# A change to a kernel

A Trainium2 kernel in raw Bass. Each change is traced through the code before it is run; then its result is given, and at the end why.

## The inputs

From the reference program:

~~~python
D_MODEL = 1024
BATCH = 1
SEQ = 256
DEPTH = 2
CHUNK = 64
N_A = DEPTH // 2
N_B = DEPTH - N_A
N_DENSE = (DEPTH + 1) // 2
N_MOE = DEPTH // 2
CONV_WIDTH = 31
HEAD_DIM = 64
N_HEADS = D_MODEL // HEAD_DIM
N_KV_HEADS = 4
GROUP = N_HEADS // N_KV_HEADS
WINDOW_CHUNKS = 2
NUM_BUCKETS = 32
MAX_DISTANCE = 128
D_FF = 2816
N_EXPERTS = 8
TOP_K = 2
D_FF_EXPERT = 3584
EPS = 1e-6
kernel_name = "yoco_conformer_swa_sink_moe"
_drawn_inputs = setup_inputs
def setup_inputs(seed: int = 0) -> dict:
    key = jax.random.key(seed)
    ks = jax.random.split(key, 32)
    f32 = jnp.float32
    def nrm(k, shape, fan_in):
        return jax.random.normal(k, shape, f32) * (fan_in ** -0.5)
    def gain(k, shape):
        return jnp.ones(shape, f32) + 0.01 * jax.random.normal(k, shape, f32)
    def small(k, shape, scale=0.01):
        return scale * jax.random.normal(k, shape, f32)
    D = D_MODEL
    return {
        "x": jax.random.normal(ks[0], (BATCH, SEQ, D), f32),
        "norm_mix_g": gain(ks[1], (DEPTH, D)),
        "norm_ffn_g": gain(ks[2], (DEPTH, D)),
        "conv_pw1_w": nrm(ks[3], (N_A, D, 2 * D), D),
        "conv_pw1_b": small(ks[4], (N_A, 2 * D)),
        "conv_dw_w": nrm(ks[5], (N_A, CONV_WIDTH, D), CONV_WIDTH),
        "conv_dw_b": small(ks[6], (N_A, D)),
        "conv_ln_g": gain(ks[7], (N_A, D)),
        "conv_ln_b": small(ks[8], (N_A, D)),
        "conv_pw2_w": nrm(ks[9], (N_A, D, D), D),
        "conv_pw2_b": small(ks[10], (N_A, D)),
        "kv_norm_g": gain(ks[11], (D,)),
        "w_k": nrm(ks[12], (D, N_KV_HEADS * HEAD_DIM), D),
        "w_v": nrm(ks[13], (D, N_KV_HEADS * HEAD_DIM), D),
        "w_q": nrm(ks[14], (N_B, D, N_HEADS * HEAD_DIM), D),
        "attn_sinks": small(ks[15], (N_B, N_HEADS), 0.5),
        "w_o": nrm(ks[16], (N_B, N_HEADS * HEAD_DIM, D), N_HEADS * HEAD_DIM),
        "rel_bias": small(ks[17], (NUM_BUCKETS, N_HEADS), 0.5),
        "ffd_w_gate": nrm(ks[18], (N_DENSE, D, D_FF), D),
        "ffd_w_up": nrm(ks[19], (N_DENSE, D, D_FF), D),
        "ffd_w_down": nrm(ks[20], (N_DENSE, D_FF, D), D_FF),
        "moe_router_w": nrm(ks[21], (N_MOE, D, N_EXPERTS), D),
        "moe_router_b": small(ks[22], (N_MOE, N_EXPERTS)),
        "moe_w_gate": nrm(ks[23], (N_MOE, N_EXPERTS, D, D_FF_EXPERT), D),
        "moe_w_up": nrm(ks[24], (N_MOE, N_EXPERTS, D, D_FF_EXPERT), D),
        "moe_w_down": nrm(ks[25], (N_MOE, N_EXPERTS, D_FF_EXPERT, D), D_FF_EXPERT),
        "final_norm_g": gain(ks[26], (D,)),
    }
def setup_inputs(seed=0):
    import zlib
    import numpy as np
    out = dict(_drawn_inputs(seed))
    spreads = {}
    factors = {'kv_norm_g': 8.0,
     'attn_sinks': 64.0,
     'final_norm_g': 31.468,
     'conv_ln_b': 2.895,
     'moe_router_b': 8.0}
    for name, (base, spread) in spreads.items():
        noise = np.random.default_rng([zlib.crc32(name.encode()), seed]).standard_normal(out[name].shape)
        drawn = base * np.exp(spread * noise) if base else spread * noise
        out[name] = __import__('jax').numpy.asarray(drawn.astype(out[name].dtype))
    for name, factor in factors.items():
        out[name] = (out[name] * factor).astype(out[name].dtype)
    return out
~~~

## The kernel

This version passes the check below. Parts that the changes do not touch are left out, as marked.

~~~python
import math
from contextlib import ExitStack
import numpy as np
import concourse.bass as bass
from concourse import mybir
P = 128
S = 256
D = 1024
TT = S // P
DC = D // P
HALF = 512
CONV = 31
# ... lines 13 to 42 left out
CV_MIX0, CV_MIX1, CV_FFN0, CV_FFN1, CV_KV, CV_PW1B, CV_DWB, CV_LNG, CV_LNB, CV_ROWS = (0, 8, 16, 24, 32, 40, 56, 64, 72,
# ... lines 44 to 51 left out
def spread(ap, dim, n):
    shape = list(ap.shape)
    shape[dim] = n
    return ap.broadcast_to(shape)
# ... lines 56 to 60 left out
def expert_units():
# ... lines 62 to 65 left out
    return [(kind, b, part) for kind, b in order for part in range(2)]
# ... lines 67 to 76 left out
def trunk(nc, x, norm_mix_g, norm_ffn_g, conv_pw1_w, conv_pw1_b, conv_dw_w, conv_dw_b, conv_ln_g,
# ... lines 78 to 81 left out
    with ctx:
        def sb(name, shape, dt=F32):
            return ctx.enter_context(nc.sbuf_tensor(name, shape, dt))
        def sem(name):
            return ctx.enter_context(nc.semaphore(name))
# ... lines 87 to 89 left out
        both = sb("both", [P, 2 * CHUNK + 2 * DC * S], F32R)
# ... lines 91 to 106 left out
        X = sb("X", [P, TT, D])
        R1 = sb("R1", [P, 2048])
        R2 = sb("R2", [P, DC * (S + CONV - 1)])
        R3 = sb("R3", [P, 3136])
        ident = sb("ident", [P, P])
        ones = sb("ones", [P, P])
        cv = sb("cv", [P, CV_ROWS])
# ... lines 114 to 131 left out
        PB = [ctx.enter_context(nc.psum_tensor(f"bank{b}", [P, HALF], F32)) for b in range(8)]
# ... lines 133 to 135 left out
        hT = R1[:, :].rearrange("p (k s) -> p k s", k=DC)
        hTb = both[:, CHUNK:CHUNK + 2 * DC * S].rearrange("p (k a s) -> p k a s", k=DC, a=2)
        hTh, hTl = hTb[:, :, 0, :], hTb[:, :, 1, :]
        upad = R2[:, :].rearrange("p (k s) -> p k s", k=DC)
        sq = R2[:, 0:2048].rearrange("p (k s) -> p k s", k=DC)
        dw = R3[:, 2816:3072].rearrange("p (k w) -> p k w", k=DC)
        rows = R3[:, 0:1024]
        pw2_bias = R3[:, 0:1024]
        cvrows = R3[0:CV_ROWS, 1024:1152]
        sig = R3[:, 1024:1536].rearrange("p (b s) -> p b s", b=2)
        vA = R3[:, 1536:1536 + DVE_CHUNKS * S].rearrange("p (k s) -> p k s", k=DVE_CHUNKS)
        vB = R1[:, 0:PE_CHUNKS * S].rearrange("p (k s) -> p k s", k=PE_CHUNKS)
        taps = prob[:, :, :, :, :].rearrange("p b t h k -> p (b t h) k")
        ln_std = R1[:, 1024:1280]
        ln_rstd = R1[:, 1280:1536]
        diag = R3[:, 2560:2816].rearrange("p (t c) -> p t c", t=TT)
        onehot = R3[0:BUCKETS, 1152:1152 + DELTAS]
        relb = R3[0:BUCKETS, 1344:1344 + HEADS]
        bias_rows = small[0:HEADS, 0:DELTAS]
        facth = ath[:, :, :].rearrange("p (c t) s -> p c (t s)", c=2)
        factl = atl[:, :, :].rearrange("p (c t) s -> p c (t s)", c=2)
        def fact_parts(i):
# ... lines 158 to 163 stand in the diff
        KTg = KT[:, CHUNK:].rearrange("p (j a s) -> p j a s", j=2, a=2)
        VB = R3[:, 1088:2112].rearrange("p (c d) -> p c d", c=4)
        probT = R1[:, :].rearrange("p (b t h q) -> p b t h q", b=2, t=TT, h=GROUP)
        softm = small[:, 0:192].rearrange("p (g v t h) -> p g v t h", g=KV_HEADS, v=6, t=TT)
        xgh = both[:, 2 * CHUNK + 2 * D:2 * CHUNK + 3 * D].rearrange("p (k s) -> p k s", k=DC)
# ... lines 169 to 172 left out
        act = R3[:, 0:512]
        iota = R3[:, 2816:3072]
        tri = R3[:, 2368:2496]
        iota_i = R3[:, 2112:2368].bitcast(I32)
# ... lines 177 to 207 left out
        stored = sem("stored")
        consts = sem("consts")
        cv_T = sem("cv_T")
        cv_ready = sem("cv_ready")
        squares = sem("squares")
# ... lines 213 to 219 stand in the diff
        glu_ready = sem("glu_ready")
        tap_act = sem("tap_act")
        tap_used = sem("tap_used")
        dwT = sem("dwT")
        v_ready = sem("v_ready")
# ... lines 225 to 232 left out
        x_upd = sem("x_upd")
# ... lines 234 to 236 left out
        fsum_ready = sem("fsum_ready")
# ... lines 238 to 293 left out
        h_high = sem("h_high")
        h_low = sem("h_low")
# ... lines 296 to 335 left out
        def tokens(ap, t):
            return ap[..., t * P:(t + 1) * P]
        def x_bank(t, half):
            return PB[2 * t + half]
        def xT_bank(k):
            return PB[4 + k // 2][:, (k % 2) * S:(k % 2 + 1) * S]
# ... lines 342 to 349 left out
        def _(sp):
# ... lines 351 to 357 left out
            for t in range(TT):
                sp.dma_start(X[:, t, :], x[0, t * P:(t + 1) * P, :]).then_inc(x_in[t], 16)
# ... lines 360 to 371 left out
            gate = ffd_w_gate[0].rearrange("(k p) f -> p k f", p=P)
            up = ffd_w_up[0].rearrange("(k p) f -> p k f", p=P)
            down = ffd_w_down[0].rearrange("(k p) f -> p k f", p=P)
            for n, (kind, i) in enumerate(dense_units()):
                if kind == "g":
                    load(U_FFD + n, gate[:, :, F_BLOCK * i:F_BLOCK * (i + 1)], 8)
                elif kind == "u":
# ... lines 379 to 392 left out
            def load_pass(i, e):
                for u, (kind, b, part) in enumerate(expert_units()):
# ... lines 395 to 414 left out
            sp.dma_start(gF, spread(final_norm_g.rearrange("(a d) -> a d", a=1), 0, P)).then_inc(gf_in, 16)
            for t in range(TT):
                for half in range(2):
                    cols = slice(half * HALF, (half + 1) * HALF)
                    sp.wait_ge(final_ready, 2 * t + half + 1)
                    sp.dma_start(out[0, t * P:(t + 1) * P, cols], X[:, t, cols]).then_inc(stored, 16)
            sp.wait_ge(stored, 16 * 2 * TT)
        @block.gpsimd
        def _(pool):
            pool.memset(ident[:, :], 0.0).then_inc(consts, 1)
            pool.memset(ones[:, :], 1.0 / D).then_inc(consts, 1)
            pool.memset(mhalf[:, :], -0.5).then_inc(consts, 1)
            pool.memset(eps[:, :], EPS).then_inc(consts, 1)
            pool.memset(upad[:, :, 0:CONV - 1], 0.0).then_inc(consts, 1)
            pool.wait_ge(consts, 5)
            pool.affine_select(out=ident[:, :], in_=ident[:, :], compare_op=ALU.not_equal, fill=1.0, base=0,
                               pattern=[[-1, P]], channel_multiplier=1).then_inc(consts, 1)
# ... lines 432 to 438 left out
            pool.dma_start(pw2_bias, spread(conv_pw2_b, 0, P)).then_inc(pw2b_in, 16)
            pool.dma_start(sinks[:, :], spread(attn_sinks, 0, P)).then_inc(late_in, 16)
            pool.dma_start(rb[:, :], spread(moe_router_b, 0, P)).then_inc(late_in, 16)
            pool.dma_start(rw[:, :, :], moe_router_w[0].rearrange("(k p) e -> p k e", p=P)).then_inc(router_in, 16)
            pool.dma_start(gB[:, :], spread(norm_ffn_g[1:2, :], 0, P)).then_inc(router_in, 16)
            pool.wait_ge(bias_row, 1)
            pool.dma_start(scratch, spread(small[0:HEADS, 0:DELTAS].rearrange("h (a d) -> h a d", a=1), 1, CHUNK))\
# ... lines 446 to 449 left out
            pool.memset(ones[:, :], 1.0).then_inc(consts, 1)
            for t in range(TT):
                root(2, t)
            pool.wait_ge(xT_done, 3 * 4)
            pool.iota(iota_i, pattern=[[1, S]], base=0, channel_multiplier=0).then_inc(consts, 1)
            pool.iota(slot_i[:, :], pattern=[[-P, 2]], base=0, channel_multiplier=1).then_inc(slot_count, 1)
            pool.memset(tri, 1.0).then_inc(consts, 1)
            pool.wait_ge(consts, 9)
            pool.affine_select(out=tri, in_=tri, compare_op=ALU.is_gt, fill=0.0, base=0,
                               pattern=[[1, P]], channel_multiplier=-1).then_inc(consts, 1)
# ... lines 460 to 475 left out
            for g in range(KV_HEADS):
                pool.wait_ge(rden_ready, g + 1)
                for t in range(TT):
                    pool.tensor_tensor(prob[:, g % 2, t], prob[:, g % 2, t],
                                       spread(softm[:, g, 5, t, :].rearrange("p (h a) -> p h a", a=1), 2, BAND),
                                       ALU.mult).then_inc(prob_ready, 1)
# ... lines 482 to 485 left out
            for t in range(TT):
                pool.wait_ge(x_upd, B_X + 2 * (t + 1))
                pool.tensor_tensor(hn[:, t, :], X[:, t, :], gB[:, :], ALU.mult).then_inc(hn_ready, 1)
                root(3, t)
            pool.wait_ge(gains_ready, 1)
            for t in range(TT):
                pool.tensor_scalar(first[:, t, :], first[:, t, :], g1[:, t:t + 1], None, ALU.mult)
                ins = pool.tensor_scalar(second[:, t, :], second[:, t, :], g2[:, t:t + 1], None, ALU.mult)
# ... lines 494 to 500 left out
            for t in range(TT):
                pool.tensor_scalar(hn[:, t, :], hn[:, t, :], rstd[:, 3, t:t + 1], None, ALU.mult).then_inc(hn_scaled, 1)
# ... lines 503 to 505 left out
            for t, part in enumerate((0, 1, 0)):
                pool.dma_start(sum_rows[t * P:(t + 1) * P, :], X[:, part, :]).then_inc(sums_begun, 16)
# ... lines 508 to 526 left out
            for t in range(TT):
                pool.dma_start(X[:, t, :], sum_rows[t * P:(t + 1) * P, :]).then_inc(x_back[t], 16)
# ... lines 529 to 531 left out
        def _(sa):
            vectors = [(CV_MIX0, norm_mix_g.rearrange("l (k p) -> (l k) p", p=P)),
                       (CV_FFN0, norm_ffn_g.rearrange("l (k p) -> (l k) p", p=P)),
# ... lines 535 to 541 left out
            def norm_square(n, t, junk):
                if n == 0:
                    sa.wait_ge(x_in[t], 16)
                else:
                    sa.wait_ge(x_upd, 4 * (n - 1) + 2 * (t + 1))
                sa.activation(junk[:, t * D:(t + 1) * D], X[:, t, :], ACT.Square,
                              accum_out=ss[:, n, t:t + 1]).then_inc(squares, 1)
            def norm_squares(n, junk):
                for t in range(TT):
                    norm_square(n, t, junk)
            def norm_out(n, dst, gain):
                for k in (0, 1, 4, 5):
                    sa.wait_ge(xT_done, 4 * n + k // 2 + 1)
                    sa.mul(dst[:, k, :], xT_bank(k), cv[:, gain + k:gain + k + 1]).then_inc(hT_act, 1)
            norm_squares(0, R1)
# ... lines 557 to 559 left out
            def make_taps(some):
                for m, (c, w) in some:
                    if m >= DIAGS:
                        sa.wait_ge(tap_used, m - DIAGS + 1)
                    sa.mul(taps[:, m % DIAGS, :], ident[:, :], dw[:, c, w:w + 1]).then_inc(tap_act, 1)
            for c in range(DC):
# ... lines 566 to 568 left out
                elif c == 4:
# ... lines 570 to 573 left out
                sa.activation(sig[:, c % 2, :], PB[2 + c // 2 % 2][:, (c % 2) * S:(c % 2 + 1) * S], ACT.Sigmoid,
                              bias=cv[:, CV_PW1B + DC + c:CV_PW1B + DC + c + 1]).then_inc(sig_ready, 1)
            def taps_to(c):
                return SHARED_TAPS + CONV * (c - DVE_CHUNKS)
            def conv_out(c):
                sa.wait_ge(tap_used, taps_to(c))
                sa.activation(v_chunk(c), PB[4 + c - DVE_CHUNKS][:, 0:S], ACT.Identity,
                              bias=cv[:, CV_DWB + c:CV_DWB + c + 1]).then_inc(v_act, 1)
# ... lines 582 to 589 left out
            for t in range(TT):
                for part, (lo, hi) in enumerate(((0, DVE_CHUNKS), (DVE_CHUNKS, DC))):
                    sa.wait_ge(vc_ready, 2 * t + part + 1)
                    sa.activation(tokens(sq[:, lo:hi, :], t), tokens(vA if part == 0 else vB, t),
# ... lines 594 to 599 left out
            for t in range(TT):
                for c in range(DC):
                    sa.wait_ge(vn_ready, 2 * t + (1 if c < DVE_CHUNKS else 2))
                    sa.activation(tokens(sq[:, c, :], t), tokens(v_chunk(c), t), ACT.Silu,
                                  bias=cv[:, CV_LNB + c:CV_LNB + c + 1],
                                  scale=cv[:, CV_LNG + c:CV_LNG + c + 1]).then_inc(s_ready, 1)
            def high_parts(n, later=0):
                for h in range(2):
                    if n >= U_MOE or half_no(n, h) >= SPLITS:
                        sa.wait_ge(halves_used, later * PASS_HALVES + (half_no(n, h) - SPLITS + 1))
                    if h == 0:
                        landed(sa, n, later)
                    sa.copy(wh[:, place(n, h), :], ring_half(n, h)).then_inc(wh_ready, 1)
            def norm_high(n, dst, gain):
# ... lines 614 to 619 stand in the diff
                sa.wait_ge(fact_ready, i + 1)
# ... lines 621 to 628 stand in the diff
                    sa.wait_ge(fact_ready, i - 1)
# ... lines 630 to 636 stand in the diff
                    sa.copy(frest[:, i % 2, 1, c, :], PB[6 + c][:, S:]).then_inc(frest_ready, 1)
                if 0 < i < FB - 1:
                    high_parts(dense_at["g", i + 1])
                fact_high(i)
                if i + 1 < FB:
                    high_parts(dense_at["u", i + 1])
            high_parts(dense_at["d", FB - 1])
            high_parts(U_KV)
            norm_squares(2, R1)
            norm_high(2, hTh, CV_KV)
# ... lines 647 to 653 stand in the diff
            for a in range(2):
                sa.copy(KTg[64 * a:64 * a + 64, :, 1, :],
                        PB[0][64:128, :].rearrange("p (j s) -> p j s", j=2)).then_inc(k_evicted, 1)
            sa.wait_ge(v_evicted, 3)
            sa.copy(VB[:, 1:4:2, :], PB[1][:, :].rearrange("p (c d) -> p c d", c=2)).then_inc(v_evicted, 1)
            high_parts(U_Q + 1)
            def queries(g):
                product_done(sa, U_Q + g)
                sa.mul(QT[:, 2 * g:2 * g + 2, :], q_bank(g)[:, :], HD ** -0.5).then_inc(q_ready, 1)
# ... lines 663 to 670 left out
            def probs_T(g):
                for t in range(TT):
                    sa.wait_ge(pT_done, TT * g + t + 1)
                    sa.copy(probT[:, g % 2, t], PB[own_bank(g) + t][:, :]).then_inc(pT_act, 1)
# ... lines 675 to 693 left out
            def router_in_T(t):
                sa.wait_ge(hrT_done, t + 1)
                sa.copy(tokens(hrT[:, 0:4, :], t), PB[4 + 2 * t][:, :].rearrange("p (k s) -> p k s", k=4))\
                    .then_inc(hrT_act, 1)
            def token_high(t):
                sa.wait_ge(hn_ready, t + 1)
                sa.wait_ge(rstd_ready, 3 * TT + t + 1)
                sa.mul(hnh[:, t, :], hn[:, t, :], rstd[:, 3, t:t + 1]).then_inc(hnh_ready, 1)
            norm_square(3, 0, R1)
            router_in_T(0)
            norm_square(3, 1, R1)
# ... lines 705 to 710 left out
            def take_rows():
                for half in range(2):
                    sa.wait_ge(rows_done, half + 1)
                    sa.copy(xg_rows[:, half * HALF:(half + 1) * HALF], PB[5 + half][:, :]).then_inc(rows_ready, 1)
            def take_xg(i):
                for q in range(2):
                    sa.wait_ge(gathered, 2 * i + q + 1)
                    sa.copy(xgh[:, 4 * q:4 * q + 4, :], PB[5 + q][:, :].rearrange("p (k s) -> p k s", k=4))\
                        .then_inc(xgh_ready, 1)
            def split_high(i, kind, b):
                for part in range(2):
                    high_parts(expert_at[kind, b, part], i)
# ... lines 723 to 725 left out
            def act_high(i, b):
                sa.wait_ge(actT_done, i * EB + (b + 1))
                sa.copy(ath[:, :, :], PB[2][:, :].rearrange("p (j s) -> p j s", j=4)).then_inc(ath_ready, 1)
            def expert_pass(i, last):
# ... lines 730 to 736 left out
                sa.copy(gate_now[:, :], slot_sums[:, 2:3]).then_inc(gate_moved, 1)
                if last:
                    sa.wait_ge(place_done, 1)
                    sa.copy(placeT[:, :], PB[7][:, 0:S]).then_inc(place_ready, 1)
# ... lines 741 to 754 left out
                for half in range(2):
                    cols = slice(half * HALF, (half + 1) * HALF)
                    if last:
                        sa.mul(yh[:, cols], PB[3 + half][:, :], gate_now[:, 0:1]).then_inc(y_high, 1)
                    else:
                        sa.mul(y_rows[:, cols], PB[3 + half][:, :], gate_now[:, 0:1]).then_inc(y_ready, 1)
# ... lines 761 to 772 left out
            for t in range(TT):
                sa.wait_ge(x_final, t + 1)
                sa.activation(R1[:, t * D:(t + 1) * D], X[:, t, :], ACT.Square,
                              accum_out=ss[:, 4, t:t + 1]).then_inc(squares, 1)
        @block.tensor
        def _(pe):
            used = [0]
            def consume(ins):
                used[0] += 1
                ins.then_inc(units_used, 1)
            def keep_busy(bank, n):
                for _ in range(n):
                    pe.matmul(PB[bank][:, 0:P], ident[:, :], ident[:, :], start=True, stop=True)
            pe.wait_ge(consts, 6)
# ... lines 787 to 792 stand in the diff
                    for k in range(DC):
                        mm = pe.matmul(xT_bank(k)[:, t * P:(t + 1) * P], X[:, t, k * P:(k + 1) * P], diag[:, t, :],
                                       start=True, stop=True)
                        if t == TT - 1 and k % 2:
                            mm.then_inc(xT_done, 1)
            def h_ready(n, k):
                pe.wait_ge(hT_dve if k // 2 % 2 else hT_act, 4 * n + k // 4 * 2 + k % 2 + 1)
            norm_T(0)
            pe.wait_ge(taps_in, 32)
            for c in range(DC):
                mm = pe.transpose(PB[3][:, 32 * c:32 * c + CONV], rows[32:32 + CONV, c * P:(c + 1) * P],
                                  ident[32:32 + CONV, 32:32 + CONV])
# ... lines 805 to 824 left out
            def add_to_mean(chunks):
                for c in chunks:
# ... lines 827 to 830 left out
                    mm = pe.matmul(PB[7][:, 0:S], ones[:, :], v_chunk(c), start=(c == 0), stop=(c == DC - 1))
# ... lines 832 to 844 left out
            keep_busy(1, 10)
            for t in range(TT):
                for c in range(DC):
                    pe.wait_ge(sq_ready, 2 * t + (1 if c < DVE_CHUNKS else 2))
                    mm = pe.matmul(PB[3 - t][:, 0:P], ones[:, :], tokens(sq[:, c, :], t), start=(c == 0),
                                   stop=(c == DC - 1))
                mm.then_inc(var_done, 1)
# ... lines 852 to 857 stand in the diff
                    w = slot(U_PW2 + k // 2).rearrange("p (k f) -> p k f", k=2)
                    for half in range(2):
                        mm = pe.matmul(x_bank(t, half)[:, :], tokens(sq[:, k, :], t),
                                       w[:, k % 2, half * HALF:(half + 1) * HALF], start=(k == 0),
                                       stop=(k == DC - 1))
                    if t == TT - 1 and k % 2:
# ... lines 864 to 870 stand in the diff
                return mm
            def parts(n, h, cols):
                return wh[:, place(n, h), cols], wl[:, place(n, h), cols]
            def column_product(n, banks, act_parts, ready):
                for h in range(2):
# ... lines 876 to 884 left out
            def row_product(n, banks, act_parts, first, last):
# ... lines 886 to 888 left out
                for h, t in order:
# ... lines 890 to 898 left out
                    elif last and h == 1:
                        mm.then_inc(tile_done, 1)
            def wide_product(n, banks, ready):
                for h in range(2):
                    split_done(pe, n, h)
                    for q in range(4):
                        k = 4 * h + q
                        ready(k)
                        for c in range(2):
                            wide, narrow = parts(n, h, slice(q * S + c * P, q * S + (c + 1) * P))
                            pe.matmul(banks[c][:, :], wide, hTb[:, k, :, :].rearrange("p a s -> p (a s)"),
# ... lines 910 to 925 stand in the diff
                if i == 0:
                    pe.wait_ge(x_upd, A_X)
                row_product(dense_at["d", i], x_bank, fact_parts(i), i == 0, i == FB - 1)
            dense_in(0)
            for i in range(1, FB):
                dense_in(i)
                dense_out(i - 1)
            dense_out(FB - 1)
# ... lines 934 to 940 stand in the diff
                    if t == 0 and k % 4 == 0:
                        split_done(pe, U_KV + 1, k // 4)
                    mm = three_passes(PB[1][:, t * S:(t + 1) * S], (tokens(hTh[:, k, :], t), tokens(hTl[:, k, :], t)),
                                      parts(U_KV + 1, k // 4, slice(k % 4 * S, (k % 4 + 1) * S)),
                                      k == 0, k == DC - 1)
            mm.then_inc(halves_used, 2)
            def query_product(g):
                if g >= 2:
                    pe.wait_ge(q_ready, g - 1)
                elif g == 1:
# ... lines 951 to 972 left out
            def values(g):
                for t in range(TT):
                    pe.wait_ge(prob_ready, TT * g + t + 1)
                    for r in range(GROUP):
                        mm = pe.transpose(PB[own_bank(g) + t][:, r * P:(r + 1) * P], prob[:, g % 2, t, r, :], ident[:, :])
# ... lines 978 to 989 left out
            def out_product(j):
# ... lines 991 to 994 left out
                row_product(U_O + j, x_bank, (hTh[:, 2 * j:2 * j + 2, :], hTl[:, 2 * j:2 * j + 2, :]), j == 0,
# ... lines 996 to 1012 left out
            for t in range(TT):
                pe.wait_ge(x_upd, B_X + 2 * (t + 1))
                for k in range(DC):
                    mm = pe.transpose(PB[4 + 2 * t + k // 4][:, k % 4 * P:(k % 4 + 1) * P], X[:, t, k * P:(k + 1) * P],
                                      ident[:, :])
                mm.then_inc(hrT_done, 1)
                if t == 0:
                    keep_busy(0, 3)
# ... lines 1021 to 1028 left out
            keep_busy(3, 11)
            pe.wait_ge(mask_ready, 1)
            pe.wait_ge(consts, 10)
            pe.matmul(PB[2][:, 0:E], tri, mask[:, 0, :], start=True, stop=True)
            pe.matmul(PB[2][:, E:2 * E], tri, mask[:, 1, :], start=True, stop=False)
            pe.matmul(PB[2][:, E:2 * E], ones[:, :], mask[:, 0, :], start=False, stop=True).then_inc(rank_done, 1)
            pe.matmul(PB[3][:, 0:E], ones[:, :], mask[:, 0, :], start=True, stop=False)
            pe.matmul(PB[3][:, 0:E], ones[:, :], mask[:, 1, :], start=False, stop=True).then_inc(counts_done, 1)
            keep_busy(7, 4)
# ... lines 1038 to 1053 left out
            def gather_T(i, begun):
                for q in range(2):
                    begun(q)
                    for k in range(4):
                        ch = (4 * q + k) * P
                        mm = pe.transpose(PB[5 + q][:, k * P:(k + 1) * P], xg_rows[:, ch:ch + P], ident[:, :])
                    mm.then_inc(gathered, 1)
            def expert_in(i, kind, b):
                bank = PB[0 if kind == "g" else 1]
                if b:
                    pe.wait_ge(sil_ready if kind == "g" else act_ready, i * EB + b)
                for part in range(2):
                    n = expert_at[kind, b, part]
                    if kind == "g" and b == 0:
# ... lines 1068 to 1100 left out
            def transpose_act(i, b):
                pe.wait_ge(act_ready, i * EB + (b + 1))
                for j in range(4):
                    mm = pe.transpose(PB[2][:, j * P:(j + 1) * P], act[:, j * P:(j + 1) * P], ident[:, :])
# ... lines 1105 to 1114 left out
            def expert_pass(i, last):
                if last:
                    for t in range(TT):
                        mm = pe.transpose(PB[7][:, t * P:(t + 1) * P], pick[:, t, :].bitcast(F32), ident[:, :])
# ... lines 1119 to 1155 left out
        def _(ve):
            chain = [0]
            def link(ins):
                chain[0] += 1
                ins.then_inc(dve, 1)
                ve.wait_ge(dve, chain[0])
            def mean_square(n, t):
                ve.wait_ge(squares, TT * n + t + 1)
                ve.tensor_scalar(ms[:, n, t:t + 1], ss[:, n, t:t + 1], 1.0 / D, EPS, ALU.mult, ALU.add)\
                    .then_inc(ms_ready, 1)
            def root_done(n, t):
                ve.wait_ge(rstd_ready, TT * n + t + 1)
            def scale_diag(n, t):
                root_done(n, t)
                ve.tensor_scalar(diag[:, t, :], ident[:, :], rstd[:, n, t:t + 1], None, ALU.mult)\
                    .then_inc(diag_ready, 1)
            def norm_out(n, dst, gain):
                for k in (2, 3, 6, 7):
                    ve.wait_ge(xT_done, 4 * n + k // 2 + 1)
                    ve.tensor_scalar(dst[:, k, :], xT_bank(k), cv[:, gain + k:gain + k + 1], None, ALU.mult)\
                        .then_inc(hT_dve, 1)
            def add_mix(n, t):
                if t == 0:
                    ve.wait_ge(tile_done, n)
                else:
                    product_done(ve, (U_FFD, U_KV, U_MOE)[n - 1] - 1)
                for half in range(2):
                    xs = X[:, t, half * HALF:(half + 1) * HALF]
                    ve.tensor_tensor(xs, x_bank(t, half)[:, :], xs, ALU.add).then_inc(x_upd, 1)
            mean_square(0, 0)
            mean_square(0, 1)
            ve.wait_ge(cv_T, 1)
            ve.tensor_copy(cv[:, :], PB[0][:, 0:CV_ROWS]).then_inc(cv_ready, 1)
            ve.wait_ge(consts, 6)
            scale_diag(0, 0)
            scale_diag(0, 1)
# ... lines 1192 to 1199 left out
            ve.wait_ge(xT_done, 4)
            for t in range(TT):
                ve.tensor_tensor(X[:, t, :], X[:, t, :], pw2_bias, ALU.add).then_inc(x_biased, 1)
            ve.wait_ge(cv_ready, 2)
            def glu(c):
                ve.wait_ge(sig_ready, c + 1)
                ve.scalar_tensor_tensor(out=upad[:, c, CONV - 1:], in0=PB[c // 2 % 2][:, (c % 2) * S:(c % 2 + 1) * S],
                                        scalar=cv[:, CV_PW1B + c:CV_PW1B + c + 1], in1=sig[:, c % 2, :],
                                        op0=ALU.add, op1=ALU.mult).then_inc(glu_ready, 1)
            def conv_tap(c, w):
                v = v_chunk(c)
                if w == 0:
                    ins = ve.tensor_scalar(v, upad[:, c, 0:S], dw[:, c, 0:1], cv[:, CV_DWB + c:CV_DWB + c + 1],
                                           ALU.mult, ALU.add)
                else:
                    ins = ve.scalar_tensor_tensor(out=v, in0=upad[:, c, w:w + S], scalar=dw[:, c, w:w + 1], in1=v,
                                                  op0=ALU.mult, op1=ALU.add)
# ... lines 1217 to 1222 left out
            for m, (c, w) in enumerate(vector_taps()):
# ... lines 1224 to 1227 left out
                elif c == DVE_CHUNKS and w == SHARED_TAPS:
# ... lines 1229 to 1239 left out
            for t in range(TT):
                mean = tokens(PB[7], t).rearrange("p (a s) -> p a s", a=1)
                ve.tensor_tensor(tokens(vA, t), tokens(vA, t), spread(mean, 1, DVE_CHUNKS), ALU.subtract)\
                    .then_inc(vc_ready, 1)
                ve.tensor_tensor(tokens(vB, t), tokens(vB, t), spread(mean, 1, PE_CHUNKS), ALU.subtract)\
                    .then_inc(vc_ready, 1)
            for t in range(TT):
                ve.wait_ge(std_ready, t + 1)
                link(ve.reciprocal(tokens(ln_rstd, t), tokens(ln_std, t)))
                r = tokens(ln_rstd, t).rearrange("p (a s) -> p a s", a=1)
                ve.wait_ge(vc_ready, 2 * t + 2)
                ve.tensor_tensor(tokens(vA, t), tokens(vA, t), spread(r, 1, DVE_CHUNKS), ALU.mult)\
                    .then_inc(vn_ready, 1)
                ve.tensor_tensor(tokens(vB, t), tokens(vB, t), spread(r, 1, PE_CHUNKS), ALU.mult)\
                    .then_inc(vn_ready, 1)
            def low_parts(n, later=0):
                for h in range(2):
                    ve.wait_ge(wh_ready, later * PASS_HALVES + (half_no(n, h) + 1))
                    ve.tensor_tensor(wl[:, place(n, h), :], ring_half(n, h), wh[:, place(n, h), :].bitcast(F32),
                                     ALU.subtract).then_inc(wl_ready, 1)
            norm_parts = [0]
            def norm_low(high_part, low_part, gain):
                for k in range(DC):
                    if k % 2 == 0:
                        norm_parts[0] += 2
                        ve.wait_ge(h_high, norm_parts[0])
                    ve.scalar_tensor_tensor(out=low_part[:, k, :], in0=xT_bank(k), scalar=cv[:, gain + k:gain + k + 1],
                                            in1=high_part[:, k, :].bitcast(F32), op0=ALU.mult,
                                            op1=ALU.subtract).then_inc(h_low, 1)
            ve.wait_ge(router_in, 32)
            ve.tensor_tensor(rw[:, :, :], rw[:, :, :],
                             spread(cv[:, CV_FFN1:CV_FFN1 + DC].rearrange("p (k a) -> p k a", a=1), 2, E),
                             ALU.mult).then_inc(rwg_ready, 1)
            ve.wait_ge(late_in, 32)
            ve.tensor_scalar(nsinks[:, :], sinks[:, :], -1.0, None, ALU.mult).then_inc(nsinks_ready, 1)
# ... lines 1275 to 1285 stand in the diff
                    ve.wait_ge(frest_ready, 4 * i + c + 1)
# ... lines 1287 to 1297 stand in the diff
                                 ALU.mult).then_inc(fact_ready, 1)
                if 0 < i < FB - 1:
                    low_parts(dense_at["g", i + 1])
                ve.wait_ge(facth_ready, i + 1)
                ve.tensor_tensor(fact_parts(i)[1], fact[:, i % 2], fact_parts(i)[0].bitcast(F32), ALU.subtract)\
                    .then_inc(factl_ready, 1)
# ... lines 1304 to 1307 left out
            for t in range(TT):
                add_mix(2, t)
                mean_square(2, t)
                scale_diag(2, t)
            norm_low(hTh, hTl, CV_KV)
            low_parts(U_KV + 1)
            for k in range(DC):
                if k % 2 == 0:
                    ve.wait_ge(q_high, k + 2)
                ve.scalar_tensor_tensor(out=ql[:, k, :], in0=xT_bank(k), scalar=cv[:, CV_MIX1 + k:CV_MIX1 + k + 1],
                                        in1=qh[:, k, :].bitcast(F32), op0=ALU.mult, op1=ALU.subtract)\
# ... lines 1319 to 1332 left out
            ve.wait_ge(consts, 8)
            ve.wait_ge(slot_count, 1)
            link(ve.tensor_copy(slot_no[:, :], slot_i[:, :]))
            link(ve.tensor_scalar(spare_row[:, :], slot_no[:, 0:1], float(S), None, ALU.add))
            link(ve.memset(token_cols[:, :, 1:2], 1.0))
            for t in range(TT):
                link(ve.tensor_scalar(token_cols[:, t, 0:1], slot_no[:, 0:1], float(t * P - S), None, ALU.add))
            link(ve.tensor_scalar(slot_no[:, 1:2], slot_no[:, 0:1], -1.0, None, ALU.mult))
            link(ve.tensor_copy(iota, iota_i))
            link(ve.memset(tabf, 0.0))
            link(ve.tensor_copy(tabf[:, 0:E], iota[:, 0:E]))
            link(ve.memset(tabf[:, 16 + E:16 + MAX_PASSES], float(P)))
            def softmax_front(g):
# ... lines 1346 to 1355 left out
                link(ve.tensor_reduce(softm[:, g, 0], prob[:, g % 2], AX.X, ALU.max))
                nsk = spread(nsinks[:, GROUP * g:GROUP * g + GROUP].rearrange("p (a h) -> p a h", a=1), 1, TT)
                sk = spread(sinks[:, GROUP * g:GROUP * g + GROUP].rearrange("p (a h) -> p a h", a=1), 1, TT)
                ve.scalar_tensor_tensor(out=softm[:, g, 1], in0=softm[:, g, 0], scalar=-1.0, in1=nsk, op0=ALU.mult,
# ... lines 1360 to 1362 left out
            def softmax_sum(g):
                ve.wait_ge(exp_done, g + 1)
                link(ve.tensor_tensor(softm[:, g, 3], softm[:, g, 3], softm[:, g, 4], ALU.add))
                ve.reciprocal(softm[:, g, 5], softm[:, g, 3]).then_inc(rden_ready, 1)
            def heads_out(g):
                ve.wait_ge(pv_done, g + 1)
                o = PB[own_bank(g)][:, :].rearrange("p (t j q) -> p t j q", t=TT, j=2)
                hi = hTh[:, 2 * g:2 * g + 2, :].rearrange("p j (t q) -> p t j q", t=TT)
                lo = hTl[:, 2 * g:2 * g + 2, :].rearrange("p j (t q) -> p t j q", t=TT)
                ve.tensor_copy(hi, o).then_inc(oh_ready, 1)
                ve.wait_ge(oh_ready, g + 1)
                ve.tensor_tensor(lo, o, hi.bitcast(F32), ALU.subtract).then_inc(o_ready, 1)
# ... lines 1375 to 1392 left out
            add_mix(3, 0)
            mean_square(3, 0)
            add_mix(3, 1)
            def router_in_T(t):
                ve.wait_ge(hrT_done, t + 1)
                ve.tensor_copy(tokens(hrT[:, 4:8, :], t), PB[5 + 2 * t][:, :].rearrange("p (k s) -> p k s", k=4))\
                    .then_inc(hrT_dve, 1)
            def token_low(t):
                ve.wait_ge(hnh_ready, t + 1)
                ve.scalar_tensor_tensor(out=hnl[:, t, :], in0=hn[:, t, :], scalar=rstd[:, 3, t:t + 1],
                                        in1=hnh[:, t, :].bitcast(F32), op0=ALU.mult,
                                        op1=ALU.subtract).then_inc(hnl_ready, 1)
            def choose(t):
                root_done(3, t)
                ve.wait_ge(logits_done, t + 1)
                link(ve.scalar_tensor_tensor(out=logit[:, t, :], in0=PB[t][:, 0:E], scalar=rstd[:, 3, t:t + 1],
                                             in1=rb[:, :], op0=ALU.mult, op1=ALU.add))
                link(ve.max(best[:, t, :], logit[:, t, :]))
                link(ve.max_index(best_i[:, t, :], best[:, t, :], logit[:, t, :]))
                link(ve.tensor_copy(bestf[:, t, :], best_i[:, t, :]))
                link(ve.tensor_scalar(first[:, t, :], iota[:, 0:E], bestf[:, t, 0:1], None, ALU.is_equal))
                link(ve.tensor_scalar(second[:, t, :], iota[:, 0:E], bestf[:, t, 1:2], None, ALU.is_equal))
            router_in_T(0)
            mean_square(3, 1)
# ... lines 1417 to 1421 left out
            ve.tensor_tensor(gap.rearrange("p (t a) -> p t a", a=1), best[:, :, 1:2], best[:, :, 0:1], ALU.subtract)\
# ... lines 1423 to 1426 left out
            link(ve.scalar_tensor_tensor(out=rankm, in0=PB[2][:, 0:2 * E].rearrange("p (t e) -> p t e", t=TT),
                                         scalar=1.0, in1=mask, op0=ALU.add, op1=ALU.mult))
            link(ve.tensor_scalar(rankm, rankm, -1.0, None, ALU.add))
# ... lines 1430 to 1433 left out
            link(ve.tensor_scalar(g2, gexp, 1.0, None, ALU.add))
            link(ve.reciprocal(g1, g2))
            ve.tensor_tensor(g2, gexp, g1, ALU.mult).then_inc(gains_ready, 1)
# ... lines 1437 to 1445 left out
            def take_rows(i):
# ... lines 1447 to 1449 left out
                ve.scalar_tensor_tensor(out=slot_sums[:, 3:4], in0=slot_sums[:, 1:2], scalar=slot_no[:, 1:2],
                                        in1=slot_sums[:, 0:1], op0=ALU.mult, op1=ALU.add).then_inc(row_step, 1)
                ve.wait_ge(row_step, 2 * i + 2)
                ve.tensor_tensor(row_next[:, :], slot_sums[:, 3:4], spare_row[:, :], ALU.add).then_inc(idx_ready, 1)
            def take_xg(i):
                for q in range(2):
                    ve.wait_ge(xgh_ready, 2 * i + q + 1)
                    ve.tensor_tensor(xgl[:, 4 * q:4 * q + 4, :], PB[5 + q][:, :].rearrange("p (k s) -> p k s", k=4),
                                     xgh[:, 4 * q:4 * q + 4, :].bitcast(F32), ALU.subtract).then_inc(xgl_ready, 1)
            def split_low(i, kind, b):
                for part in range(2):
                    low_parts(expert_at[kind, b, part], i)
            link(ve.tensor_scalar(over, PB[3][:, 0:E], float(P), None, ALU.is_gt))
            link(ve.tensor_tensor_scan(cum, ones[:, 0:E], over, 0.0, ALU.mult, ALU.add))
            link(ve.tensor_tensor(wide, over, iota[:, 0:E], ALU.mult))
            for j in range(MAX_PASSES - E):
                link(ve.scalar_tensor_tensor(out=best[:, 0, :], in0=cum, scalar=float(j + 1), in1=wide,
                                             op0=ALU.is_equal, op1=ALU.mult, accum_out=tabf[:, E + j:E + j + 1]))
            link(ve.tensor_scalar(tabf[:, 32:33], cum[:, E - 1:E], float(E), None, ALU.add))
            link(ve.tensor_scalar(tabf[:, 33:34], cum[:, E - 1:E], float(E - 1), None, ALU.add))
# ... lines 1470 to 1477 left out
            def act_low(i, b):
                ve.wait_ge(ath_ready, i * EB + (b + 1))
                ve.tensor_tensor(atl[:, :, :], PB[2][:, :].rearrange("p (j s) -> p j s", j=4),
                                 ath[:, :, :].bitcast(F32), ALU.subtract).then_inc(atl_ready, 1)
            def gate_up(i, b):
                ve.wait_ge(sil_ready, i * EB + (b + 1))
                product_done(ve, expert_at["u", b, 1], i)
                ve.tensor_tensor(act, PB[1][:, :], act, ALU.mult).then_inc(act_ready, 1)
# ... lines 1486 to 1491 left out
            def expert_pass(i, last):
# ... lines 1493 to 1518 left out
                else:
                    for half in range(2):
                        cols = slice(half * HALF, (half + 1) * HALF)
                        ve.wait_ge(y_high, half + 1)
                        ve.scalar_tensor_tensor(out=yl[:, cols], in0=PB[3 + half][:, :], scalar=gate_now[:, 0:1],
                                                in1=yh[:, cols].bitcast(F32), op0=ALU.mult,
                                                op1=ALU.subtract).then_inc(y_low, 1)
# ... lines 1526 to 1536 left out
            def final_scale(t, half):
                cols = slice(half * HALF, (half + 1) * HALF)
                root_done(4, t)
                ve.scalar_tensor_tensor(out=X[:, t, cols], in0=X[:, t, cols], scalar=rstd[:, 4, t:t + 1],
                                        in1=gF[:, cols], op0=ALU.mult, op1=ALU.mult).then_inc(final_ready, 1)
# ... lines 1542 to 1552 left out
    half, exact = BUCKETS // 2, BUCKETS // 4
# ... lines 1554 to 1575 left out
~~~

## The check

Each version is built for the chip and then run in the instruction-level simulator with its race detector on. The run must end, and the outputs must be finite and agree with the reference within bounds. A version can fail by a data race, a semaphore race, a deadlock, NaN or inf, wrong values, a read of memory that it has not written, or a refusal by the build. The simulator fills memory that was never written with NaN and refuses most reads of bytes that still belong to an earlier tile.

## Change 1, to the kernel above

~~~diff
--- before.py
+++ after.py
@@ -158,6 +158,7 @@
             return (qh[:, 0:2, :], ql[:, 0:2, :]) if i == FB - 1 else (facth, factl)
         fsil = R3[:, 0:1024].rearrange("p (b c) -> p b c", b=2)
         fact = R3[:, 1024:2048].rearrange("p (b j s) -> p b j s", b=2, j=2)
+        row1 = R3[:, 2048:2304].rearrange("p (a s) -> p a s", a=1)
         frest = R2[:, 0:2048].rearrange("p (b a c s) -> p b a c s", b=2, a=2, c=2)
         QT = R2[:, 0:2048].rearrange("p (k s) -> p k s", k=DC)
         KT = R3[:, 0:CHUNK + KV_HEADS * S]
@@ -213,7 +214,11 @@
         ms_ready = sem("ms_ready")
         rstd_ready = sem("rstd_ready")
         diag_ready = sem("diag_ready")
+        row_made = sem("row_made")
+        row_scale = sem("row_scale")
         xT_done = sem("xT_done")
+        xT_first = sem("xT_first")
+        frow_ready = sem("frow_ready")
         hT_act = sem("hT_act")
         hT_dve = sem("hT_dve")
         sig_ready = sem("sig_ready")
@@ -614,6 +619,12 @@
                 for k in range(DC):
                     sa.wait_ge(xT_done, 4 * n + k // 2 + 1)
                     sa.mul(dst[:, k, :], xT_bank(k), cv[:, gain + k:gain + k + 1]).then_inc(h_high, 1)
+            def norm_high_tile(t, done, base=0):
+                for k in range(DC):
+                    if k % 2 == 0:
+                        sa.wait_ge(done, base + k // 2 + 1)
+                    sa.mul(tokens(hTh[:, k, :], t), tokens(xT_bank(k), t), cv[:, CV_FFN0 + k:CV_FFN0 + k + 1])\
+                        .then_inc(h_high, 1)
             def fact_high(i):
                 if 0 < i < FB - 1:
                     product_done(sa, dense_at["d", i - 1])
@@ -621,8 +632,12 @@
                 sa.copy(fact_parts(i)[0], fact[:, i % 2]).then_inc(facth_ready, 1)
             high_parts(dense_at["g", 0])
             high_parts(dense_at["u", 0])
-            norm_squares(1, R1)
-            norm_high(1, hTh, CV_FFN0)
+            norm_square(1, 0, R1)
+            norm_high_tile(0, xT_first)
+            norm_high_tile(1, xT_done, 4)
+            norm_square(1, 1, R1)
+            sa.wait_ge(row_made, 1)
+            sa.copy(row1[:, 0, :], PB[0][:, 0:S]).then_inc(row_scale, 1)
             for i in range(FB):
                 product_done(sa, dense_at["g", i])
                 if i >= 2:
@@ -630,7 +645,7 @@
                 for c in range(2):
                     sa.copy(frest[:, i % 2, 0, c, :], PB[4 + c][:, S:]).then_inc(frest_ready, 1)
                 high_parts(dense_at["d", i - 1] if i else dense_at["g", 1])
-                sa.wait_ge(fsum_ready, i + 1)
+                sa.wait_ge(frow_ready, i + 1)
                 sa.activation(fsil[:, i % 2, :], fsil[:, i % 2, :], ACT.Silu).then_inc(fsil_ready, 1)
                 product_done(sa, dense_at["u", i])
                 for c in range(2):
@@ -647,7 +662,7 @@
             high_parts(U_KV + 1)
             for k in range(DC):
                 if k % 2 == 0:
-                    sa.wait_ge(h_low, DC + k + 2)
+                    sa.wait_ge(h_low, 2 * DC + k + 2)
                 sa.mul(qh[:, k, :], xT_bank(k), cv[:, CV_MIX1 + k:CV_MIX1 + k + 1]).then_inc(q_high, 1)
             high_parts(U_Q)
             product_done(sa, U_KV)
@@ -787,6 +802,19 @@
             keep_busy(1, 17)
             pe.wait_ge(params_in, 16 * 7)
             pe.transpose(PB[0][:, 0:CV_ROWS], cvrows, ident[0:CV_ROWS, 0:CV_ROWS]).then_inc(cv_T, 1)
+            def raw_T(n, t, done):
+                for half in range(2):
+                    pe.wait_ge(x_upd, 4 * (n - 1) + 2 * t + half + 1)
+                    for k in range(4 * half, 4 * half + 4):
+                        mm = pe.transpose(xT_bank(k)[:, t * P:(t + 1) * P], X[:, t, k * P:(k + 1) * P], ident[:, :])
+                        if done is not None and k % 2:
+                            mm.then_inc(done, 1)
+            def scale_row(n):
+                pe.wait_ge(diag_ready, TT * n + TT)
+                pe.wait_ge(consts, 7)
+                for t in range(TT):
+                    mm = pe.matmul(PB[0 if n == 1 else 2][:, t * P:(t + 1) * P], ones[:, :], diag[:, t, :], start=True, stop=True)
+                mm.then_inc(row_made, 1)
             def norm_T(n):
                 for t in range(TT):
                     pe.wait_ge(diag_ready, TT * n + t + 1)
@@ -852,6 +880,8 @@
             keep_busy(1, 10)
             for t in range(TT):
                 for k in range(DC):
+                    if t == 1 and k == 4:
+                        raw_T(1, 0, xT_first)
                     if t == 0 and k % 2 == 0:
                         landed(pe, U_PW2 + k // 2)
                     pe.wait_ge(s_ready, DC * t + k + 1)
@@ -864,7 +894,9 @@
                         consume(mm)
                 if t == 0:
                     mm.then_inc(tile_done, 1)
-            keep_busy(7, 10)
+            keep_busy(0, 2)
+            pe.wait_ge(h_low, DC)
+            raw_T(1, 1, xT_done)
             def three_passes(out_bank, a, b, start, stop, **kw):
                 for n, (lhs, rhs) in enumerate(((a[0], b[0]), (a[1], b[0]), (a[0], b[1]))):
                     mm = pe.matmul(out_bank, lhs, rhs, start=start and n == 0, stop=stop and n == 2, **kw)
@@ -910,16 +942,17 @@
                                       start=(k == 0), stop=False)
                             mm = pe.matmul(banks[c][:, 0:S], narrow, hTh[:, k, :], start=False, stop=(k == DC - 1))
                     mm.then_inc(halves_used, 1)
-            norm_T(1)
             def dense_in(i):
                 for kind, bank, free in (("g", 4, fsum_ready), ("u", 6, fact_ready)):
                     if i:
                         pe.wait_ge(free, i)
                     elif kind == "g":
-                        pe.wait_ge(h_low, 4)
+                        pe.wait_ge(h_low, DC + 4)
+                    else:
+                        scale_row(1)
                     def ready(k):
                         if i == 0 and kind == "g":
-                            pe.wait_ge(h_low, k + 1)
+                            pe.wait_ge(h_low, DC + k + 1)
                     wide_product(dense_at[kind, i], (PB[bank], PB[bank + 1]), ready)
             def dense_out(i):
                 pe.wait_ge(factl_ready, i + 1)
@@ -934,7 +967,7 @@
             norm_T(2)
             pe.wait_ge(x_upd, B_X)
             def kv_input(k):
-                pe.wait_ge(h_low, DC + k + 1)
+                pe.wait_ge(h_low, 2 * DC + k + 1)
             column_product(U_KV, lambda j: PB[0][:, j * S:(j + 1) * S], (hTh, hTl), kv_input)
             for t in range(TT):
                 for k in range(DC):
@@ -1275,11 +1308,23 @@
             low_parts(dense_at["g", 0])
             low_parts(dense_at["u", 0])
             ve.wait_ge(x_biased, 2)
-            for t in range(TT):
-                add_mix(1, t)
-                mean_square(1, t)
-                scale_diag(1, t)
-            norm_low(hTh, hTl, CV_FFN0)
+            def norm_low_tile(t):
+                for k in range(DC):
+                    if k % 2 == 0:
+                        norm_parts[0] += 2
+                        ve.wait_ge(h_high, norm_parts[0])
+                    ve.scalar_tensor_tensor(out=tokens(hTl[:, k, :], t), in0=tokens(xT_bank(k), t),
+                                            scalar=cv[:, CV_FFN0 + k:CV_FFN0 + k + 1],
+                                            in1=tokens(hTh[:, k, :], t).bitcast(F32), op0=ALU.mult,
+                                            op1=ALU.subtract).then_inc(h_low, 1)
+            add_mix(1, 0)
+            mean_square(1, 0)
+            scale_diag(1, 0)
+            norm_low_tile(0)
+            add_mix(1, 1)
+            norm_low_tile(1)
+            mean_square(1, 1)
+            scale_diag(1, 1)
             for i in range(FB):
                 product_done(ve, dense_at["g", i])
                 for c in range(2):
@@ -1287,11 +1332,17 @@
                     ins = ve.tensor_tensor(fsil[:, i % 2, c * S:(c + 1) * S], PB[4 + c][:, 0:S], frest[:, i % 2, 0, c, :],
                                            ALU.add)
                 ins.then_inc(fsum_ready, 1)
+                if i == 0:
+                    ve.wait_ge(row_scale, 1)
+                ve.wait_ge(fsum_ready, i + 1)
+                gate = fsil[:, i % 2, :].rearrange("p (c s) -> p c s", c=2)
+                ve.tensor_tensor(gate, gate, spread(row1, 1, 2), ALU.mult).then_inc(frow_ready, 1)
                 low_parts(dense_at["d", i - 1] if i else dense_at["g", 1])
                 product_done(ve, dense_at["u", i])
                 for c in range(2):
                     ve.wait_ge(frest_ready, 4 * i + 2 + c + 1)
                     link(ve.tensor_tensor(fact[:, i % 2, c, :], PB[6 + c][:, 0:S], frest[:, i % 2, 1, c, :], ALU.add))
+                link(ve.tensor_tensor(fact[:, i % 2], fact[:, i % 2], spread(row1, 1, 2), ALU.mult))
                 ve.wait_ge(fsil_ready, i + 1)
                 ve.tensor_tensor(fact[:, i % 2].rearrange("p j s -> p (j s)"),
                                  fact[:, i % 2].rearrange("p j s -> p (j s)"), fsil[:, i % 2, :],
~~~

### Trace

1. The diff, hunk by hunk.
 - New view `row1 = R3[:, 2048:2304]`, shape [P,1,256].
 - New semaphores `row_made`, `row_scale`, `xT_first`, `frow_ready`.
 - ScalarE: `norm_high_tile` per token tile; norm 1 order becomes square 0, high tile 0, high tile 1, square 1, then copy PB[0] into `row1`. Silu waits `frow_ready`; `h_low` bases go from DC to 2*DC.
 - TensorE: `raw_T`, `scale_row`; `raw_T(1,0,xT_first)` inside the pw2 loop at t=1,k=4; `keep_busy(7,10)` becomes `keep_busy(0,2)`, a wait and `raw_T(1,1,xT_done)`; `norm_T(1)` goes; dense waits shift by DC; `scale_row(1)` before the first up product.
 - VectorE: `norm_low_tile`, new order, the `row1` multiply on the gate and on `fact`.

2. Arithmetic of the idea. Before, hT = gain·x·rstd. Now hT = gain·x, and gate and up sums are scaled per token afterwards. `scale_row` computes ones.T @ diag[t], where diag[t] = ident·rstd; with `ones` = 1.0 every output partition holds rstd of token column s. Layout of gate is [f, token], and `spread(row1, 1, 2)` gives [P,2,256], matching. But `ones` begins as 1/D and is set to 1.0 by `pool.memset(ones[:, :], 1.0).then_inc(consts, 1)`. Counts: five memsets, affine_select 6, then this memset 7, iota 8, tri memset 9, affine 10. `consts >= 7` is therefore the memset, if the hidden Pool lines add none; `ve.wait_ge(consts, 8)` before iota and `pe` waiting 10 for tri agree. Increments beyond 7 come later on Pool.

3. Can Pool reach that memset before `scale_row`? It stands after `bias_row` and hidden lines, then `root(2, t)` follows. `root(1,t)` should come before it, in lines 446 to 449. If Pool waits there for root(1, 1), that needs `ms_ready` from `mean_square(1,1)`, which needs `squares` from `norm_square(1,1,R1)`, which needs `x_upd` 4, all before `scale_row`. ScalarE runs square 1 after high tile 1, which needs `xT_done` 5..8, from `raw_T(1,1)`, before `scale_row`. No cycle so far. The last use of old `ones` as 1/D is the variance matmul, before; the memset's guard stands in hidden lines and root(1) depends on x_upd, hence on pw2 after the variance.

4. X updates and `raw_T(1,0)`. `add_mix(1, 0)` waits `tile_done` 1, issued by `if t == 0: mm.then_inc(tile_done, 1)` after the t=0 loop. TensorE at t=1,k=4 waits `x_upd` 1 and 2. Here 4*(n-1)+2*t+half+1 = 1, 2. VectorE reaches it after `low_parts` of two dense units, which wait on `wh_ready` from `high_parts` on ScalarE; those need landed weights and slots. Do g0 and u0 need ring slots freed by the remaining pw2 units (`consume` at t=1, k odd)? TensorE at t=1 has consumed k=1 and 3 only when it blocks. Before the change the same `low_parts` preceded `add_mix(1,0)`, but TensorE did not block on it. How many ring slots exist is left out. The load order puts pw2 before FFD; g and u units are two. With units freed through k=3 of pw2, two slots more are free than at the start, besides those of earlier units; the number is not visible, so no failure can be derived.

5. Banks of `raw_T(1,0)`: xT_bank(k) = PB[4..7], token half t. The pw2 t=0 uses PB[0], PB[1]; t=1 uses PB[2], PB[3]. PB[4..6] held conv outputs, read by ScalarE `conv_out`, ended before vc. PB[7] held the mean; VectorE reads it in the subtracts, `vc_ready`; Silu needs `vn_ready`, later on VectorE in the same queue, and TensorE waits `s_ready` DC+5 first. That closes PB[7]. The pw2 accumulation in PB[2], PB[3] stays open, while the transposes target other banks, so `first_mm` clears nothing there.

6. `raw_T` with `start` flags: each transpose overwrites; k and k+1 share a bank in disjoint columns and neither accumulates, so cleared bits do no harm. For t=1, `raw_T(1,1)` writes the other 128 columns of the same banks while VectorE may read tile 0. The line `pe.wait_ge(h_low, DC)` holds it until all eight tile 0 low parts are done; ScalarE's reads precede through `h_high`. Does keep_busy(0,2) touch PB[0]? add_mix(1,0) reads PB[0], PB[1]. TensorE has passed `x_upd` 2 in raw_T(1,0), so both reads are over.

7. `add_mix(1,1)` waits `product_done(ve, U_FFD - 1)`, the last pw2 unit, consumed at t=1,k=7. VectorE reaches it after `norm_low_tile(0)`, which needs `h_high` 2,4,6,8 from `norm_high_tile(0, xT_first)`. `xT_first` counts k=1,3,5,7 → 1..4; waits k//2+1 = 1..4. `raw_T(1,0)` is done before k=4. No cycle. `xT_done` for n=1: 5..8, base 4 gives 5..8, and for n=2 4*2+1=9 stays right.

8. ScalarE `norm_square(1,0,R1)` waits x_upd 2 and writes R1[:,0:1024]. R1 also holds vB and ln_std, ln_rstd in 1024:1536. Is vB still being read? vB is R1[:, 0:PE_CHUNKS*S]; Silu reads it on ScalarE for both tiles, and TensorE's s_ready is past DC+4 only at raw_T(1,0). ScalarE queue: Silu of all tiles precede the `high_parts` copies on the same engine, VectorE waits for those copies' `wh_ready` in `low_parts` before `add_mix(1, 0)`, so x_upd 2 covers the Silus, and the old version had this same square 0 wait; VectorE's vB writes precede `vn_ready`, consumed by those Silus. Square 1 writes R1[:,1024:2048] after x_upd 4: later still.

9. hTh and hTl in `both` columns: previous contents? The unchanged `norm_high(1,…)` wrote them after `xT_done`, which followed all pw2; now it writes after only pw2 k=3 of t=1. `both` columns alias hidden views? sq is in R2, vA in R3, vB in R1; the printed views of `both` are hTb and xgh (MoE). `taps` is in `prob`; wh and wl are separate by name. The views on lines 169 to 172 are left out. Nothing printed conflicts.

10. `h_low`/`h_high` totals. norm_parts after two tiles = 16; tile 0 waits 2..8, tile 1 waits 10..16; KV waits 18..24 while ScalarE's `h_high` reaches 24. `h_low` = 16, then KV 17..24: `2*DC+k+1` for kv_input, and `2*DC+k+2` for qh. Dense g: DC+4, DC+k+1. Are there other users of `h_low` or `h_high` in hidden lines? The Q product uses q names. The readers printed all moved.

11. `row1` region R3[:, 2048:2304]. fsil 0:1024, fact 1024:2048, diag 2560:2816, dw 2816:3072. vA = R3[:, 1536:1536+DVE_CHUNKS*S]; with PE_CHUNKS at most four (vB must end at or before ln_std's 1024, banks 4..6 give PE_CHUNKS = 3 given PB[7] is the mean), DVE_CHUNKS is 5 if so: 1536+1280 = 2816, overlapping diag and row1, but used up before. Is vA finished before VectorE writes diag, and ScalarE row1? Both come after Silus. `iota_i` = R3[:, 2112:2368] overlaps row1! Pool writes it after `pool.wait_ge(xT_done, 3 * 4)`, that is norm 2's transposes, after the last dense product on TensorE and after VectorE's add_mix(2), which follows every row1 read in its queue. VB = 1088:2112 reaches into row1 only with columns 2048:2112, and those are written after KV. KT 0:1088. Those close, since norm_T(2) needs diag(2) from VectorE behind the reads.

12. `diag` reuse: `scale_diag(1,t)` writes after norm 0's transposes; `scale_row(1)` reads, waiting diag_ready 4. scale_diag(2) overwrites after add_mix(2), which follows `row_scale`. root(1,0) may fire early. No other reader of diag for n=1 remains.

13. `scale_row(1)` into PB[0]: add_mix(1,0) read is over; ScalarE reads after row_made 1. `dense_out(0)` writes PB[0] as x_bank(0,0) with a wait `if i == 0: pe.wait_ge(x_upd, A_X)` and `factl_ready` 1. factl(0) follows VectorE's gate multiply after `row_scale` ≥ 1, so the copy is done. The two matmuls share a bank with disjoint columns: complete groups each. fp32 ones × fp32 diag: legal pair, 128 columns.

14. Order of ScalarE against TensorE: ScalarE waits `row_made` before dense i=0. TensorE: dense_in(0) g first, needing split_done of g0 only and h_low up to 16, then `scale_row(1)` needs diag_ready 4 from VectorE `scale_diag(1,1)`, needing rstd from squares on ScalarE, before its row_made wait. Then u. No cycle. Does g's wide_product start before `add_mix` etc.? PB[4], PB[5] are overwritten when k=0 h_low ≥ DC+4 = 12: xT_bank 0..3 read; that covers PB[4], PB[5] for k 0..3. Then u writes PB[6], PB[7] after h_low 16.

15. Dense loop. `fsum_ready` frees PB[4], PB[5]: unaffected. `frow_ready` increments once per i on VectorE; Silu waits i+1. The gate multiply waits on its own `fsum_ready` i+1; the first fsil half is incremented only by c=1's instruction, but both are VectorE. Is c=0's add covered? The multiply waits on c=1's completion, on a strict FIFO engine; the same form served the Silu. `fact` multiply: `link` waits each; it runs before the fsil multiply. VectorE's `fact` WAR with `facth` copy at i-2 closes as before. `fact_ready` at the end frees PB[6], PB[7]. Shapes: fact[:, i%2] is [P,2,256]; row1 broadcast [P,2,256]. Semaphore budget: the 256 on the core, of which some are reserved; four more; the total is hidden, roughly 130 lines' worth of declarations at most.

16. X hazard: `raw_T` reads X[t] raw, in place of `diag`. Later writer add_mix(2) is ordered after norm. The ScalarE square only reads. `raw_T(1,1)` waits x_upd 3, 4, from add_mix(1,1), placed after norm_low_tile(0); fine. Precision: split high/low stays relative, and unscaled values are of order one.

17. Weighing. The riskiest new accesses are `row1` across `iota_i`, closed by `xT_done` 12, and the raw transposes' banks, closed by `h_low` DC. The residual doubt is ring slots in step 4 and hidden Pool lines around the `ones` memset. The forecast is a pass.

Verdict before the run: it passes the check (chance of passing: 77 in 100).

### Result

The version passed the check. It also gave the right result on a Trainium2 chip.

## Why change 1 passed

A near version failed with a data race:

~~~text
PsumBankConflict: PSUM bank conflict (core 0): PE WRITE(bank4) and the earlier DVE READ(bank4) both use PSUM bank 4, partitions 0-31, and nothing orders them: the earlier instruction is DVE instruction #227 and engine PE is only synchronized with DVE instructions through #226.
[cut]
~~~

From that version to this one:

~~~diff
--- before.py
+++ after.py
@@ -947,5 +947,7 @@
                     if i:
                         pe.wait_ge(free, i)
-                    elif kind == "u":
+                    elif kind == "g":
+                        pe.wait_ge(h_low, DC + 4)
+                    else:
                         scale_row(1)
                     def ready(k):
~~~

The place that could most easily have broken is the first gate product. `wide_product` writes `banks[0]` and `banks[1]`, here PB[4] and PB[5], from its first trip. Those banks still hold the transposes for k = 0 to 3 (`PB[4 + k // 2]`), which VectorE reads in `norm_low_tile(1)`.

The per-k wait `pe.wait_ge(h_low, DC + k + 1)` asks for only 9 at k = 0. That proves the low part of k = 0 is done, while k = 1 may still be reading PB[4] and k = 2 and 3 have yet to read PB[5]. The passing version waits `pe.wait_ge(h_low, DC + 4)`, which is 12: tile 0's eight and tile 1's first four. ScalarE's reads are covered too, since each low pair waits for its `h_high` pair.

The near version lacks that wait. Its message says PE writes bank4 while synchronized with DVE only through #226, the read being #227. Likely #226 is k = 0 and #227 is k = 1. The message gives the ordering rule. The Trainium skill adds that two engines in one bank and quadrant must be kept apart by semaphore, because the hardware does not arbitrate. The near version on a chip: not run.

PB[6] and PB[7] follow after the gate product's k = 7 has waited for 16.

The trace in hindsight. The forecast was right. Step 14 decided it: "PB[4], PB[5] are overwritten when k=0 h_low ≥ DC+4 = 12" rests on the wait that the near version lacks, though step 17 ranked `row1` and the raw transposes as riskier.

Step 5 is false in "TensorE waits `s_ready` DC+5 first". `raw_T(1, 0, xT_first)` stands ahead of the `s_ready` wait for k = 4, so the last value waited for is that of k = 3, DC + 4 = 12. The conclusion stands: VectorE issues every mean subtract before its first `vn_ready` multiply.

Steps 4, 9, 11 and 15 rested in part on left-out lines: ring slots, views of `both`, the chunk split and the semaphore total. Steps 2 and 3 rested on left-out Pool lines. The run ended cleanly, which settles the ring-slot doubt about a hang.

To carry over. When a product reuses PSUM banks that another engine still reads, compare its first wait with the last read of every bank written on the first trip, not only with the operand for that trip.
